# A change to a kernel

A Trainium2 kernel in raw Bass. Each change is traced through the code before it is run; then its result is given, and at the end why.

## The inputs

From the reference program:

~~~python
D_MODEL = 1024
BATCH = 1
SEQ = 512
DEPTH = 1
DEC_BATCH = 1
DEC_SEQ = 32
PAST_LEN = 512
CHUNK = 64
D_LRU = 1024
LRU_BLOCKS = 16
LRU_BW = D_LRU // LRU_BLOCKS
LRU_C = 8.0
CONV_W = 4
M_HEADS = 4
M_HD = 256
D_M = M_HEADS * M_HD
CONV_CH = D_LRU + 2 * D_M
IN_COLS = CONV_CH + 2 * D_M + 2 * M_HEADS + 2 * D_MODEL
N_GROUPS = 4
EXP_PER_GROUP = 4
N_EXPERTS = N_GROUPS * EXP_PER_GROUP
TOP_K_IN_GROUP = 2
D_EXPERT = 512
EPS = 1e-6
kernel_name = "hawk_mlstm_hmoe_streaming_step"
~~~

The reference program's inputs, by name, type and shape:

~~~text
x_prompt: float32 [1, 512, 1024]
x_sample: float32 [1, 32, 1024]
state_conv: float32 [1, 1, 3, 3072]
state_lru: float32 [1, 1, 1024]
state_mlstm_C: float32 [1, 1, 4, 256, 256]
state_mlstm_n: float32 [1, 1, 4, 256]
state_mlstm_m: float32 [1, 1, 4]
g_mix: float32 [1, 1024]
w_in: float32 [1, 1024, 7176]
b_igate: float32 [1, 4]
b_fgate: float32 [1, 4]
conv_w: float32 [1, 4, 3072]
conv_b: float32 [1, 3072]
lru_wr: float32 [1, 16, 64, 64]
lru_br: float32 [1, 1024]
lru_wi: float32 [1, 16, 64, 64]
lru_bi: float32 [1, 1024]
lru_lambda: float32 [1, 1024]
m_gn: float32 [1, 1024]
w_pa: float32 [1, 1024, 1024]
w_pb: float32 [1, 1024, 1024]
w_out: float32 [1, 1024, 1024]
g_ffn: float32 [1, 1024]
w_group: float32 [1, 1024, 4]
b_group: float32 [1, 4]
w_erouter: float32 [1, 4, 1024, 4]
b_erouter: float32 [1, 4, 4]
w_gate: float32 [1, 16, 1024, 512]
w_up: float32 [1, 16, 1024, 512]
w_down: float32 [1, 16, 512, 1024]
g_final: float32 [1024]
~~~

## The kernel

This version passes the check below. Parts that the changes do not touch are left out, as marked.

~~~python
from contextlib import ExitStack, contextmanager
import concourse.bass as bass
from concourse import mybir
P = 128
F32 = mybir.dt.float32
F32R = mybir.dt.float32r
BF16 = mybir.dt.bfloat16
I32 = mybir.dt.int32
U32 = mybir.dt.uint32
ALU = mybir.AluOpType
ACT = mybir.ActivationFunctionType
AX = mybir.AxisListType
ds = bass.ds
class Steps:
    def __init__(self, eng, sem):
        self.eng, self.sem, self.base, self.n = eng, sem, 0, 0
    def do(self, ins):
        self.n += 1
        ins.then_inc(self.sem, 1)
    def wait(self):
        self.eng.wait_ge(self.sem, self.base + self.n)
    def link(self, ins):
        self.do(ins)
        self.wait()
    @contextmanager
    def loop(self, count, per, start=0):
        base = self.base + self.n
        with self.eng.Fori(start, start + count) as i:
            self.base, self.n = i * per + (base - start * per), 0
            yield i
        assert self.n == per, f"{self.n} steps in the body, not {per}"
        self.base, self.n = base + count * per, 0
# ... lines 33 to 37 left out
):
    D = x_prompt.shape[2]
    LP, LS = x_prompt.shape[1], x_sample.shape[1]
    N = LP + LS
    HB = N // 2
    KT = D // P
    JP = LP // P
    J = JP + 1
# ... lines 46 to 54 left out
    NG, EG = w_erouter.shape[1], w_erouter.shape[3]
    NE, F = w_gate.shape[1], w_gate.shape[3]
    FT = F // P
    NR = NG + NG * EG
# ... lines 59 to 65 stand in the diff
    win = w_in[0].rearrange("(k p) n -> p k n", p=P)
    wpa = w_pa[0].rearrange("(k p) n -> p k n", p=P)
    wpb = w_pb[0].rearrange("(k p) n -> p k n", p=P)
    wout = w_out[0].rearrange("(k p) n -> p k n", p=P)
# ... lines 70 to 84 left out
    with ExitStack() as ctx:
        def sem(name):
            return ctx.enter_context(nc.semaphore(name))
        def dram(name, shape, dt):
# ... lines 89 to 95 stand in the diff
        def cut(name, n):
            cuts[name] = size[0]
            size[0] += -(-n // 8) * 8
        for name, n in (
            ("xh", KT * N), ("xl", KT * N), ("xpad", P - LS), ("w", RS * 2 * KT * P),
# ... lines 101 to 107 left out
            ("small", 96), ("sig", 2 * N), ("counts", NE + EXTRA + 2 + P),
        ):
            cut(name, n)
        base = -(-nc.sbuf_base // 32) * 32
        rounded = ctx.enter_context(nc.sbuf_tensor("MEM_R", [P, size[0]], F32R))
        plain = nc.alloc_sbuf_tensor_at("MEM", [P, size[0]], F32, offset=base)
        def source(tensor, name, *dims, plus=0):
# ... lines 115 to 117 left out
            v = nc.alloc_sbuf_tensor_at(tensor, [P, n], F32, offset=base + 4 * (cuts[name] + plus))[:, :]
            return v if len(dims) == 1 else v.rearrange("p (a b) -> p a b", a=dims[0])
        def at(name, *dims, plus=0, mem=plain):
# ... lines 121 to 123 left out
            v = mem[:, cuts[name] + plus:cuts[name] + plus + n]
# ... lines 125 to 138 left out
        xh, xl = parts("xh", KT, N)
        xflat = [at("xh", KT * N + P - LS, plus=m * KT * N, mem=rounded) for m in range(2)]
# ... lines 141 to 143 left out
        assert cuts["en"] == cuts["mb"] + H * N
# ... lines 145 to 173 left out
        row = {n: at("tmp", N, plus=m * N)[0:H] for m, n in enumerate(["i", "lf", "b"])}
        f_rows, f_abs = (at("tmp", N, plus=m * N)[32:32 + H] for m in range(2))
        row |= {n: at("og", N, plus=m * N)[0:H] for m, n in enumerate(["g", "M"])}
        row |= {n: at("v", N, plus=m * N)[0:H] for m, n in enumerate(["mt", "t1"])}
        row |= {n: at("rs", N, plus=m * N)[0:H] for m, n in enumerate(["wk", "ex"])}
        inter_row = at("nout", LS)[0:H]
        mout = at("small", 2, plus=0)[0:H]
        b_i, m0 = (at("small", 1, plus=2 + m)[0:H] for m in range(2))
        b_f = at("small", 1, plus=4)[32:32 + H]
        eps = at("small", 1, plus=6)
        warm = at("small", 1, plus=64)
        ssq = at("small", J, plus=8)
        rstd = at("small", J, plus=14)
        newt = at("small", J, plus=48)
        cl = at("small", KT, plus=20)
        ltmp = at("small", KT, plus=28)
        neg_last = at("small", 2, plus=36)[0:H]
        x_junk = at("en", D)
        x2_junk = at("rs", D // 2)
        zeros = at("my", D, plus=(KT - 2) * N)
# ... lines 194 to 205 left out
        assert cuts["qs"] + KT * 2 * LS <= cuts["ident"]
        late0 = 4 * KT * N - 2 * H * N
        sig2 = [at("sig", N, plus=m * N) for m in range(2)]
        mrg_in = [source(f"MERGED{m}", "q", N, plus=late0 + m * N) for m in range(2)]
        assert cuts["q"] + late0 + 2 * N <= cuts["ident"]
        x2 = at("xh", J, D)
        gffn = at("xh", D, plus=J * D)
        gfin = at("xh", D, plus=J * D + D)
        wr = at("xh", KT, NR, plus=J * D + 2 * D)
        brt = at("xh", NR, plus=J * D + 2 * D + KT * NR)
        CH = MC * F
        raw_at = [cuts["mb"] + c * CH for c in range(6)]
        split_at = [cuts["w"] + c * 2 * CH for c in range(4)] + [raw_at[5] + CH + m * 2 * CH for m in range(2)]
        rows_at, tail_at = split_at[3] + 2 * CH - cuts["w"], split_at[5] + 2 * CH - cuts["w"]
        assert cuts["w"] + rows_at + 2 * KT * P + F <= raw_at[0] and cuts["w"] + tail_at + F <= cuts["ident"]
        chunk_dims = [(MC, F)] * 4 + [(FT // 2, D)] * 2
        moe_hl = [parts("w", *dims, plus=a - cuts["w"]) for a, dims in zip(split_at, chunk_dims)]
        moe_raw = [source(f"CHUNK{c}", "w", *dims, plus=raw_at[c] - cuts["w"]) for c, dims in enumerate(chunk_dims)]
        at0 = split_at[4] - cuts["q"]
        def late(plus, *dims, mem=plain):
            return at("q", *dims, plus=at0 + plus, mem=mem)
        assert cuts["q"] + at0 + J * D + 2 * D + 2 * N <= cuts["ident"]
        T = late(0, J, D)
        tT = late(J * D, 2, D)
        o = [J * D + 2 * D + KT * NR + NR]
        def small(*dims):
            n = 1
            for d in dims:
                n *= d
            got = at("xh", *dims, plus=o[0])
            o[0] += n
            assert o[0] <= cuts["w"] - cuts["xh"], o[0]
# ... lines 238 to 244 stand in the diff
        A12, tp12 = small(2, J, NE), small(2, J, NE)
        ne, ext, xex, xin = small(NE), small(NE), small(NE), small(NE)
        ssqp, half_ms = small(J, 2), small(J)
        tot = small(1)
        ioe = small(EXTRA)
        cmp8 = small(EXTRA, NE)
        te = small(TAB)
        tok_in, tok_first = small(J), small(J)
        io_tab, io_rank = at("counts", TAB), at("counts", P, plus=TAB)
        NX = TAB - NE
        bf_words = nc.alloc_sbuf_tensor_at("AT", [P, 2 * 2 * N], BF16, offset=base + 4 * (cuts["q"] + at0 + J * D + 2 * D))
        at_rank = [bf_words[:, m * J * P:(m + 1) * J * P].rearrange("p (j n) -> p j n", j=J) for m in range(2)]
        bf0 = 2 * J * P
        at_tile = bf_words[:, bf0:bf0 + 4 * J * NE].rearrange("p (m j n) -> p m j n", m=2, j=J)
        at_extra = bf_words[:, bf0:bf0 + 4 * J * NX].rearrange("p (m j n) -> p m j n", m=2, j=J)
        bf0 += 4 * J * NE
        ones_b, tri_b = bf_words[:, bf0:bf0 + P], bf_words[:, bf0 + P:bf0 + 2 * P]
# ... lines 262 to 274 stand in the diff
        hid = at("w", F, plus=rows_at + 2 * KT * P)
        sg = at("w", F, plus=tail_at)
        hidT = parts("xh", FT, P, plus=J * D)
        yt = at("sig", D)
        idcur = at("small", 2, plus=60).bitcast(U32)
        assert cuts["v1"] + D <= cuts["cols"] and cuts["sig"] + D <= cuts["counts"]
        ya, yb = at("w", J, D), at("w", J, D, plus=J * D)
        last_hl = [parts("w", FT // 2, D, plus=a - cuts["w"]) for a in split_at[0:2]]
# ... lines 283 to 285 left out
        assert 4 * D <= 2 * CH and 2 * N <= CH
        fin = x2
        PJ = ctx.enter_context(nc.psum_tensor("PJ", [P, 4, 512], F32))
        MS = ctx.enter_context(nc.psum_tensor("MS", [P, 2, 512], F32))
        NM = ctx.enter_context(nc.psum_tensor("NM", [P, 2, 512], F32))
# ... lines 291 to 295 left out
        small_out, rows_zeroed, waits_passed = sem("small_out"), sem("rows_zeroed"), sem("waits_passed")
        ms_full, ms_free, pj_full, pj_free = sem("ms_full"), sem("ms_free"), sem("pj_full"), sem("pj_free")
        nm_full, nm_free = sem("nm_full"), sem("nm_free")
        steps_v, steps_a, steps_p = sem("steps_v"), sem("steps_a"), sem("steps_p")
# ... lines 300 to 319 left out
        choices_ready, cum_done, places_ready, slots_done, route_ready = (
            sem(n) for n in ("choices_ready", "cum_done", "places_ready", "slots_done", "route_ready"))
        chunk_in, chunk_hi, chunk_lo, chunk_used = (
            [sem(f"chunk_{what}{c}") for c in range(6)] for what in ("in", "hi", "lo", "used"))
        xg_in, xT_full, xT_hi, xgT_ready = sem("xg_in"), sem("xT_full"), sem("xT_hi"), sem("xgT_ready")
# ... lines 325 to 331 stand in the diff
            sem(n) for n in ("sum_ready", "sum_squares", "fin_root", "fin_out"))
        fin_ready = [sem(f"fin_ready{j}") for j in range(J)]
        rows_of = [P] * JP + [LS]
        CONSTS, LATE_CONSTS = [0], [0]
        NCONST, NLATE = 12, 13
        ORDER = [JP] + list(range(JP))
        HALF = D // 2
# ... lines 339 to 345 left out
        def tok(j):
            return slice(P * j, P * j + rows_of[j])
        def part_a(hd):
            return PJ_A0 if isinstance(hd, int) and hd == 0 else hd * PJ_HEAD + (PJ_LOOP - PJ_HEAD)
# ... lines 350 to 363 left out
        def out_bank(j):
            return PJ[0:rows_of[j], j, :] if j < JP else NM[0:rows_of[j], 1, :]
        out_low = NM[LS:2 * LS, 1, :]
        def await_step(eng, semaphore, value):
            eng.wait_ge(semaphore, value)
            eng.sem_inc(waits_passed, 1)
        def three_passes(pe, out, w, x, first, last):
            for n, (a, b) in enumerate(THREE):
# ... lines 372 to 375 left out
        def _(sp):
            def group(cols, w_slot):
                sp.dma_start(raw[w_slot], win[:, :, cols]).then_inc(raw_in[w_slot], 16)
            for j in range(J):
                src = x_prompt[0, tok(j), :] if j < JP else x_sample[0]
                sp.dma_start(x_in[0:rows_of[j], j, :], src).then_inc(x_in_landed[j], 16)
# ... lines 382 to 398 left out
            def load_group(hd, g, wait=True):
                if wait:
                    await_step(sp, pj_full, group_used(hd, g - RS) if g >= RS else group_used(hd - 1, g - RS + NGR))
                group(ds(GROUPS[g] + hd * CT * P, P), g % RS)
            def load_gates(hd):
                for m, w in enumerate((lru_wr, lru_wi)):
# ... lines 405 to 412 left out
            def store_state(hd, evicted=14):
                await_step(sp, ms_free, hd * MS_HEAD + (MS_PRE + 2 + evicted))
                for m, (dC, dn) in enumerate(((p_C, p_n), (s_C, s_n))):
# ... lines 416 to 418 left out
                load_group(0, g, wait=False)
            sp.wait_ge(consts, NCONST)
            load_gates(0)
            load_state(0)
# ... lines 423 to 429 stand in the diff
                load_group(0, g)
            for g in range(RS - 2):
                load_group(1, g)
            def head_loads(hd, ahead):
                for g in range(RS - 2, NGR):
                    load_group(hd, g)
                    if g == RS - 1:
                        await_step(sp, pj_full, hd * PJ_HEAD + (PJ_B0 - PJ_HEAD + 10))
# ... lines 438 to 461 left out
            def mix_loads(n):
                for m in (1, 2, 3):
                    await_step(sp, mix_full, n * 4 + (m - 3))
                    load_mix(n, m)
            for m in (1, 2, 3):
                await_step(sp, mix_full, m + 1 + (m == 3))
# ... lines 468 to 470 left out
            with sp.Fori(2, NCT2 - 1) as n:
                mix_loads(n)
                await_step(sp, mix_full, n * 4 + 1)
# ... lines 474 to 501 left out
            def loads(cs, tile, e):
                for c in cs:
                    await_step(sp, chunk_lo[c], tile)
# ... lines 505 to 510 left out
            last = sp.value_load(last_i[0:1, 0:1], min_val=NE - 1, max_val=TILES - 1)
            with sp.Fori(2, TILES) as i:
                with sp.If(i + 1 < last):
                    e_next = sp.value_load(te_i[0:1, ds(i + 1, 1)], min_val=0, max_val=NE - 1)
# ... lines 515 to 518 left out
            for j in ORDER:
                sp.wait_ge(fin_ready[j], 1)
                dst = y_prompt[0, P * j:P * (j + 1), :] if j < JP else y_sample[0]
                sp.dma_start(dst, fin[0:rows_of[j], j, :]).then_inc(fin_out, 16)
            sp.wait_ge(fin_out, 16 * J)
        @block.gpsimd
        def _(pool):
# ... lines 526 to 544 left out
            const(pool.affine_select(out=tri, in_=ones, compare_op=ALU.is_gt, fill=0.0, base=0,
                                     pattern=[[1, P]], channel_multiplier=-1))
            const(pool.affine_select(out=sel, in_=sel, compare_op=ALU.is_equal, fill=0.0, base=0,
                                     pattern=[[1, H], [0, P]], channel_multiplier=-1))
            def low(w, slot):
                await_step(pool, hi_done, w + 1)
                hi, lo = hl[slot]
                tt(lo, raw[slot], hi.bitcast(F32), ALU.subtract).then_inc(lo_done, 1)
            def low_group(hd, g):
                low(hd * NGR + (1 + g), g % RS)
            def masks(hd):
                for j in range(J):
                    await_step(pool, dexp_ready, hd * J + (j + 1))
                    d = dp[:, j, P * j:P * j + P] if j < JP else dp[0:LS, j, 0:LS]
                    pool.affine_select(out=d, in_=d, compare_op=ALU.is_ge, fill=0.0, base=0,
                                       pattern=[[1, rows_of[j]]], channel_multiplier=-1).then_inc(masked, 1)
            pool.wait_ge(rows_scanned, 1)
            for m, dst in enumerate((p_m, s_m)):
# ... lines 563 to 574 left out
            for m, half in enumerate(halves):
                pool.wait_ge(branch_hi, 1 + m)
                tt(branch[0][1][:, half], lru_y[:, half], branch[0][0][:, half].bitcast(F32), ALU.subtract).then_inc(branch_split[0], 1)
# ... lines 578 to 585 left out
            def count(out, pattern, mult=0):
                late_const(pool.iota(out, pattern=pattern, base=0, channel_multiplier=mult, allow_small_or_imprecise_dtypes=True))
            pool.wait_ge(mix_full, 4 * NCT2)
            count(io4, [[0, J], [1, NG]])
            count(ioe, [[1, EXTRA]])
            count(te, [[1, TAB]])
            count(tok_in, [[0, J]], 1)
            count(tok_first, [[P, J]])
            count(io_tab, [[1, TAB]])
# ... lines 595 to 600 left out
            for x in (tok_in, tok_first):
                late_const(pool.affine_select(out=x, in_=x, compare_op=ALU.is_ge, fill=0.0, base=N - 1,
# ... lines 603 to 611 left out
            for u, j in enumerate(ORDER):
                pool.wait_ge(t_ready, u + 1)
                pool.dma_start(t_dram[tok(j), :], T[0:rows_of[j], j, :]).then_inc(t_out, 16)
            def gather_rows(index):
                pool.indirect_dma_start(out=xg, out_offset=None, in_=t_dram,
                                        in_offset=bass.IndirectOffsetOnAxis(ap=index, axis=0)).then_inc(xg_in, 16)
            def gather(col):
                pool.tensor_copy(idcur[:, 0:1], ids[:, ds(col, 1)]).then_inc(steps_p, 1)
                await_step(pool, steps_p, col - 1)
# ... lines 621 to 623 left out
            gather_rows(ids[:, 0:1])
            pool.wait_ge(xT_full, 1)
            gather_rows(ids[:, 1:2])
            def stage(i):
# ... lines 628 to 649 stand in the diff
                    n = rows_of[j]
                    if m:
                        pool.wait_ge(ya_in[j], 16)
                    pool.indirect_dma_start(out=x2[0:n, j, :], out_offset=None, in_=y_dram,
                                            in_offset=bass.IndirectOffsetOnAxis(ap=slot_i[0:n, m, j:j + 1], axis=0),
# ... lines 655 to 657 left out
        def _(act):
# ... lines 659 to 663 left out
            for batch in X_BATCHES:
                for j in batch:
                    n = rows_of[j]
                    act.wait_ge(x_in_landed[j], 16)
                    st.link(act.activation(x_junk[0:n], x_in[0:n, j, :], ACT.Square, accum_out=ssq[0:n, j:j + 1]))
# ... lines 669 to 676 left out
            for j in range(J):
                n = rows_of[j]
                for half in range(2):
                    u = 2 * j + half
                    act.wait_ge(ms_full, u + 1)
                    act.copy(xh[:, 4 * half:4 * half + 4, tok(j)], MS[:, half, :].rearrange("p (m n) -> p m n", m=4)[:, :, 0:n])\
# ... lines 683 to 689 left out
            st.link(act.activation(ltmp, lam, ACT.Abs))
            st.link(act.activation(ltmp, ltmp, ACT.Exp, scale=-1.0))
# ... lines 692 to 695 left out
            gates_of = PJ[:, 2:4, 0:HB]
# ... lines 697 to 699 left out
            st.link(act.activation(f_abs, f_rows, ACT.Abs))
            st.link(act.activation(f_abs, f_abs, ACT.Exp, scale=-1.0))
# ... lines 702 to 707 left out
            def pj(u):
                return PJ[:, 2 * (u % 2):2 * (u % 2) + 2, :]
# ... lines 710 to 728 left out
            def squares(hd):
                act.wait_ge(nm_full, hd + 1)
                act.wait_ge(ms_free, hd * MS_HEAD + (MS_PRE + 2 + 11))
                act.activation(sq[:, :, 0:LP], NM[:, :, 0:LP], ACT.Square)
# ... lines 733 to 736 left out
            def second_part(hd, inputs=(4, 5)):
# ... lines 738 to 745 left out
                if isinstance(hd, int) and hd == 0:
# ... lines 747 to 752 left out
                    act.sem_inc(ms_free, 2)
# ... lines 754 to 757 left out
                def gates(c):
                    for m, name in enumerate(("br", "bi")):
# ... lines 760 to 792 left out
            for m, src in enumerate((row["M"], row["ex"])):
# ... lines 794 to 807 left out
            with act.Fori(1, H) as hd:
# ... lines 809 to 814 left out
                weights_exp(hd)
                to_conv(hd, 3)
                high_group(hd, 7)
                sigmoid_qk(hd, 2)
# ... lines 819 to 825 stand in the diff
            def gate(n, m):
                high_mix(n, m + 3)
                act.wait_ge(mix_full, n * 4 + (m + 1))
                if not (isinstance(n, int) and n == 0):
# ... lines 830 to 838 left out
            for m, kts in enumerate(by_head):
# ... lines 840 to 852 left out
            def x2_square(u, half):
                j, cols = ORDER[u], slice(half * HALF, (half + 1) * HALF)
                n = rows_of[j]
# ... lines 856 to 859 left out
            def turned_x2(u, half):
                n = rows_of[ORDER[u]]
# ... lines 862 to 866 left out
            def finish_x2(u):
                j = ORDER[u]
                n = rows_of[j]
# ... lines 870 to 884 left out
            def high_chunk(c, i):
                act.wait_ge(chunk_in[c], i * 16 + 16)
                if not (isinstance(i, int) and i == 0):
# ... lines 888 to 893 left out
                act.wait_ge(xT_full, n)
                act.copy(xgT[0].rearrange("p k n -> p (k n)"), MS.rearrange("p a n -> p (a n)")).then_inc(xT_hi, 1)
            def result(i):
                act.wait_ge(chunk_used[5], i)
# ... lines 898 to 904 stand in the diff
                act.activation(sg, PJ[:, 0, :], ACT.Sigmoid).then_inc(sg_ready, 1)
            def turned_hidden(i):
# ... lines 907 to 913 stand in the diff
            act.activation(dv, dv, ACT.Exp).then_inc(routing_exps, 1)
            act.activation(warm, eps, ACT.Sigmoid)
            high_chunk(0, 1)
            gate(0)
# ... lines 918 to 926 left out
            def stage(i):
                high_chunk(0, i + 1)
                gate(i)
                high_chunk(1, i + 1)
                high_chunk(2, i + 1)
# ... lines 932 to 944 stand in the diff
                    stage(i)
            gate(last)
            for c in (4, 5):
                act.wait_ge(chunk_in[c], last * 16 + 16)
                await_step(act, chunk_used[c - 4], last + 1)
                act.copy(last_hl[c - 4][0], moe_raw[c]).then_inc(chunk_hi[c], 1)
            act.wait_ge(hT_full, last + 1)
            act.copy(last_hT[0].rearrange("p f n -> p (f n)"), NM[:, 0, :]).then_inc(hT_hi, 1)
            act.activation(warm, eps, ACT.Sqrt)
            for c in range(2):
                await_step(act, chunk_lo[c], last + 1)
            act.wait_ge(chunk_used[5], last)
            act.activation(y_hl[0][0], PJ[:, 2:4, :].rearrange("p a n -> p (a n)"), ACT.Copy,
                           scale=slot_w[:, ds(last - 1, 1)]).then_inc(y_hi, 1)
            for half in range(2):
                act.wait_ge(last_full, half + 1)
                act.activation(y_hl[1][0][:, 512 * half:512 * half + 512], PJ[:, half, :], ACT.Copy,
                               scale=slot_w[:, ds(last, 1)]).then_inc(y_hi, 1)
            for group in FIN_SETS:
                for u in group:
                    j = ORDER[u]
                    n = rows_of[j]
# ... lines 967 to 972 left out
        def _(pe):
# ... lines 974 to 979 left out
            def pj(u):
                return PJ[:, 2 * (u % 2):2 * (u % 2) + 2, :]
            pe.wait_ge(gmix_in, 16)
            for half in range(2):
                spread = pe.matmul(NM[:, half, :], ones[0:1, :], gm_row[:, half * HALF:(half + 1) * HALF], start=True, stop=True)
            spread.then_inc(gmix_spread, 1)
            for j in range(J):
                n = rows_of[j]
# ... lines 988 to 1004 left out
            def project(hd, g):
# ... lines 1006 to 1008 left out
                columns(b, g % RS, hd * NGR + (1 + g), (xh, xl), pj_full)
# ... lines 1010 to 1022 left out
            columns(pj(1), RS - 1, 0, (xh, xl), pj_full)
            def second_part(hd):
# ... lines 1025 to 1027 left out
                if isinstance(hd, int) and hd == 0:
                    gate_columns()
                await_step(pe, bd_in, hd * 64 + 64)
# ... lines 1031 to 1158 left out
            def out_pass(u, kt, half):
                j, c = ORDER[u], half * 4 + kt // 2
                cols = slice((kt % 2) * HALF, (kt % 2 + 1) * HALF)
                if j == JP:
                    hi, lo = (hl[out_slot(c)][a].rearrange("p k n -> p (k n)")[:, cols] for a in range(2))
                    if kt == 0:
                        pe.matmul(NM[0:2 * LS, 1, :], merged_s[:, kt, :], hi, start=True, stop=False)
                    ins = pe.matmul(out_bank(j), merged_s[:, kt, 0:LS], lo, start=False, stop=False)
                    if kt:
                        ins = pe.matmul(NM[0:2 * LS, 1, :], merged_s[:, kt, :], hi, start=False, stop=kt == KT - 1)
# ... lines 1169 to 1172 left out
            for kt in range(KT):
                pe.wait_ge(merged_split, kt + 2)
                pe.wait_ge(lo_done, W_OUT + kt // 2 + 1)
                for u in range(J):
                    if kt == 0 and u:
                        pe.wait_ge(mul_done, 2 * (NCT2 - 1) + 1 + (ORDER[u] >= 2))
# ... lines 1179 to 1185 left out
            pe.matmul(NM[:, 0, 0:J * NR], ident, lg.rearrange("p j n -> p (j n)"), start=True, stop=False)
            def turn_x2(u, half):
                j = ORDER[u]
                n = rows_of[j]
# ... lines 1190 to 1196 left out
            def logits(u, half):
                j = ORDER[u]
                n = rows_of[j]
                pe.wait_ge(tT_ready[half], u + 1)
                for kt in range(4 * half, 4 * half + 4):
                    last = pe.matmul(NM[0:n, 0, j * NR:(j + 1) * NR], tT[:, u % 2, kt * P:kt * P + n], wr[:, kt, :],
# ... lines 1203 to 1222 left out
            b = NM[:, 1, 0:(J + 1) * NE]
            pe.matmul(b, tri_b, AA.rearrange("p j e -> p (j e)"), start=True, stop=False)
            for j in range(J):
                n = rows_of[j]
                last = pe.matmul(b[:, (j + 1) * NE:(J + 1) * NE].rearrange("p (j e) -> p j e", e=NE), ones_b[0:n, :],
                                 AA[0:n, j, :].unsqueeze(1).to_broadcast([n, J - j, NE]), start=False, stop=j == J - 1)
            last.then_inc(cum_done, 1)
            for m in range(2):
                pe.wait_ge(places_ready, m + 1)
                for j in range(J):
                    n = rows_of[j]
                    last = pe.matmul(NM[:, 0, 128:128 + 2 * NE], at_rank[m][0:n, j, :], at_tile[0:n, m, j, :],
                                     start=m + j == 0, stop=m == 1 and j == J - 1)
            last.then_inc(slots_done, 1)
            def extra_slots():
                pe.wait_ge(places_ready, 3)
# ... lines 1239 to 1245 stand in the diff
                await_step(pe, xg_in, n * 16)
                for half in range(2):
                    for m in range(4):
                        last = pe.transpose(MS[:, half, P * m:P * m + P], xg[:, (4 * half + m) * P:(4 * half + m + 1) * P], ident)
# ... lines 1250 to 1252 left out
            def gate_up(i):
                pe.wait_ge(xgT_ready, i + 1)
                for c in range(4):
                    pe.wait_ge(chunk_lo[c], i + 1)
                    for m in range(MC):
                        kt = (c % 2) * MC + m
                        last = three_passes(pe, PJ[:, c // 2, :], lambda a: xgT[a][:, kt, :], lambda a: moe_hl[c][a][:, m, :],
# ... lines 1260 to 1267 stand in the diff
                    for half in range(2):
                        for m in range(FT // 2):
                            f = (c % 2) * (FT // 2) + m
                            last = three_passes(pe, PJ[:, 2 + half, :], lambda a: hidT[a][:, f, :],
                                                lambda a: moe_hl[c][a][:, m, half * 512:(half + 1) * 512], f == 0, f == FT - 1)
                    last.then_inc(chunk_used[c], 1)
            def turn_hidden(i):
                pe.wait_ge(hid_ready, i + 1)
                for f in range(FT):
                    last = pe.transpose(NM[:, 0, f * P:(f + 1) * P], hid[:, f * P:(f + 1) * P], ident)
                last.then_inc(hT_full, 1)
            gate_up(0)
            turn_rows(2)
# ... lines 1281 to 1286 stand in the diff
            turn_hidden(1)
            last = pe.value_load(last_i[0:1, 0:1], min_val=NE - 1, max_val=TILES - 1)
            with pe.Fori(2, TILES) as i:
                with pe.If(i < last):
# ... lines 1291 to 1299 left out
            for half in range(2):
                for c in (4, 5):
                    await_step(pe, chunk_lo[c], last + 1)
                    for m in range(FT // 2):
                        f = (c % 2) * (FT // 2) + m
                        done = three_passes(pe, PJ[:, half, :], lambda a: last_hT[a][:, f, :],
                                            lambda a: last_hl[c - 4][a][:, m, half * 512:(half + 1) * 512], f == 0, f == FT - 1)
                done.then_inc(last_full, 1)
            sums = MS, NM, PJ[:, 2:4], PJ[:, 0:2], MS
            def pick_rows(t, u):
                j = ORDER[u]
                n = rows_of[j]
# ... lines 1312 to 1329 left out
        def _(dve):
            st = Steps(dve, steps_v)
            tt, ts, stt = dve.tensor_tensor, dve.tensor_scalar, dve.scalar_tensor_tensor
            dve.sem_inc(ms_free, 2)
            dve.sem_inc(pj_free, 3)
            dve.sem_inc(pj_full, 1)
            dve.sem_inc(nm_free, 1)
            dve.sem_inc(conv_done, 2)
            dve.sem_inc(silu_done, 2)
            dve.sem_inc(head_out, 64)
            dve.sem_inc(merged_split, 1)
# ... lines 1341 to 1343 left out
            def refine(steps, rows, cols):
                r, s, m = rstd[rows, cols], newt[rows, cols], ssq[rows, cols]
                steps.link(dve.reciprocal(r, r))
                steps.link(ts(m, m, 1.0 / D, EPS, ALU.mult, ALU.add))
                steps.link(tt(s, r, r, ALU.mult))
                steps.link(tt(s, s, m, ALU.mult))
                steps.link(ts(s, s, -0.5, 1.5, ALU.mult, ALU.add))
                steps.link(tt(r, r, s, ALU.mult))
            def normalise(j):
                n = rows_of[j]
                x = x_in[0:n, j, :].rearrange("p (a n) -> p a n", a=2)
                stt(x, x, rstd[0:n, j:j + 1], NM[0:n, :, :], ALU.mult, ALU.mult).then_inc(xn_ready, 1)
            def rest_of_x(j):
                n = rows_of[j]
                for half in range(2):
                    dve.wait_ge(xh_ready, 2 * j + half + 1)
                    x = MS[:, half, :].rearrange("p (m n) -> p m n", m=4)[:, :, 0:n]
                    tt(xl[:, 4 * half:4 * half + 4, tok(j)], x, xh[:, 4 * half:4 * half + 4, tok(j)].bitcast(F32), ALU.subtract)\
                        .then_inc(x_split, 1)
                    dve.wait_ge(x_split, 2 * j + half + 1)
                    dve.sem_inc(ms_free, 1)
# ... lines 1365 to 1384 left out
            dve.sem_inc(v_turned, 1)
            dve.wait_ge(hi_done, 1)
            tt(hl[RS - 1][1], raw[RS - 1], hl[RS - 1][0].bitcast(F32), ALU.subtract).then_inc(lo_done, 1)
# ... lines 1388 to 1390 left out
            for g in range(3):
                dve.wait_ge(hi_done, 2 + g)
                tt(hl[g][1], raw[g], hl[g][0].bitcast(F32), ALU.subtract).then_inc(lo_done, 1)
# ... lines 1394 to 1415 left out
            def low(w, slot):
                await_step(dve, hi_done, w + 1)
                tt(hl[slot][1], raw[slot], hl[slot][0].bitcast(F32), ALU.subtract).then_inc(lo_done, 1)
            def distances(hd):
                for j in range(J):
                    n = rows_of[j]
                    d, m = (dp[:, j, P * j:LP], slice(P * j, LP)) if j < JP else (dp[0:n, j, 0:LS], slice(LP, N))
                    ts(d, line(Mb[0:n, ds(hd, 1), m]), gcol[0:n, j, ds(hd, 1)], 0.0, ALU.subtract, ALU.max).then_inc(dist_ready, 1)
                for c in range(CT):
                    st.do(ts(n0rep[:, c, :], ones, v2t[:, ds(hd * CT + (V2C["n0"] + c), 1)], None, ALU.mult))
            def conv(hd, t):
# ... lines 1427 to 1438 left out
                for tap in range(1, TAPS):
                    ins = stt(dst, buf[:, tap:tap + LN_], cw[tap], dst, ALU.mult, ALU.add)
                    st.link(ins) if tap < TAPS - 1 else ins.then_inc(conv_done, 1)
            def silu(hd, s):
# ... lines 1443 to 1446 left out
                else:
                    stt(x, x, float(HD) ** -0.5, bsig[:, s % 2, :], ALU.mult, ALU.mult).then_inc(silu_done, 1)
            def lru(hd, c):
# ... lines 1450 to 1452 left out
                stt(r, r, 1.0, tmp[:, 3, :], ALU.add, ALU.mult).then_inc(poly_ready, 1)
# ... lines 1454 to 1583 left out
            def gated(n, m, products):
# ... lines 1585 to 1588 left out
                tt(dst, PJ[:, 2 * m:2 * m + 2, 0:HB], xv, ALU.mult).then_inc(mul_done, 1)
            dve.wait_ge(my_done, H)
            gated(0, 0, 3)
            for m, kts in enumerate(by_head):
                dve.wait_ge(branch_hi, 3 + m)
                tt(branch[1][1][:, kts], m_y[:, kts], branch[1][0][:, kts].bitcast(F32), ALU.subtract).then_inc(branch_split[1], 1)
            dve.wait_ge(head_out, 64 * H + 64)
            gated(0, 1, 5)
            def merge(n):
# ... lines 1598 to 1606 left out
                dve.sem_inc(merged_split, 1)
# ... lines 1608 to 1618 left out
            dve.sem_inc(ms_free, 1)
            dve.wait_ge(late_in, 16 * (5 + NG))
            tt(wr, wr, gffc.unsqueeze(2).to_broadcast([P, KT, NR]), ALU.mult).then_inc(gw_ready, 1)
# ... lines 1622 to 1643 left out
            for u in range(J):
                j = ORDER[u]
                n = rows_of[j]
# ... lines 1647 to 1654 left out
                st.link(dve.reciprocal(r_, r_))
                st.link(tt(s_, r_, r_, ALU.mult))
                st.link(tt(s_, s_, m_, ALU.mult))
                st.link(ts(s_, s_, -0.5, 1.5, ALU.mult, ALU.add))
# ... lines 1659 to 1663 left out
            def low_chunk(c, i):
                dve.wait_ge(chunk_hi[c], i + 1)
                tt(moe_hl[c][1], moe_raw[c], moe_hl[c][0].bitcast(F32), ALU.subtract).then_inc(chunk_lo[c], 1)
            st.wait()
            L = st.link
            def spread(x, n):
                return x.unsqueeze(2).to_broadcast([P, J, n])
            def first_max(x, best, onehot, index):
                L(dve.tensor_reduce(best, x, AX.X, ALU.max))
                L(tt(onehot, x, spread(best, NG), ALU.is_lt))
                L(stt(onehot, onehot, 64.0, io4, ALU.mult, ALU.add))
                L(dve.tensor_reduce(index, onehot, AX.X, ALU.min))
                L(tt(onehot, io4, spread(index, NG), ALU.is_equal))
            gl = lg[:, :, 0:NG]
            first_max(gl, gmax, ohg, gidx)
            eg = lg[:, :, NG:NR].rearrange("p j (g e) -> p j g e", g=NG)
            L(tt(chosen, eg, ohg.unsqueeze(3).to_broadcast([P, J, NG, EG]), ALU.mult))
            L(dve.tensor_reduce(es, chosen.rearrange("p j g e -> p j e g"), AX.X, ALU.add))
            for m in range(2):
                first_max(es, v12[:, m, :], ohe[:, m], i12[:, m, :])
                if m == 0:
                    L(stt(es, ohe[:, 0], -3.0e38, es, ALU.mult, ALU.add))
            for m in range(2):
                st.do(tt(A12[:, m].rearrange("p j (g e) -> p j g e", g=NG), ohg.unsqueeze(3).to_broadcast([P, J, NG, EG]),
                         ohe[:, m].unsqueeze(2).to_broadcast([P, J, NG, EG]), ALU.mult))
            st.wait()
            tt(AA[:, 0:J, :], A12[:, 0], A12[:, 1], ALU.add).then_inc(choices_ready, 1)
            def spread2(x, n):
                return x.unsqueeze(3).to_broadcast([P, 2, J, n])
            def token(x, n):
                return x.unsqueeze(1).unsqueeze(3).to_broadcast([P, 2, J, n])
            for m, x in enumerate((tok_in, tok_first)):
                st.do(tt(at_tile[:, :, :, m * NE:(m + 1) * NE], A12, token(x, NE), ALU.mult))
            ior = io_rank.unsqueeze(1).to_broadcast([P, J, P])
            dve.wait_ge(cum_done, 1)
            cum = NM[:, 1, 0:J * NE].rearrange("p (j e) -> p j e", j=J).unsqueeze(1).to_broadcast([P, 2, J, NE])
            L(tt(tp12, cum, A12, ALU.mult))
            L(dve.tensor_reduce(r12, tp12, AX.X, ALU.add))
            for m in range(2):
                tt(at_rank[m], ior, spread(r12[:, m, :], P), ALU.is_equal).then_inc(places_ready, 1)
            st.do(dve.tensor_copy(ne, NM[:, 1, J * NE:(J + 1) * NE]))
            st.do(tt(t4, gl, spread(gmax, NG), ALU.subtract))
            tt(dv, v12[:, 1, :], v12[:, 0, :], ALU.subtract).then_inc(gaps_ready, 1)
            dve.wait_ge(slots_done, 1)
            L(dve.tensor_copy(tp12[:, 0, 0, :], NM[:, 0, 128 + NE:128 + 2 * NE]))
            L(tt(ids[:, 0:NE], NM[:, 0, 128:128 + NE], tp12[:, 0, 0, :], ALU.add))
            dve.sem_inc(route_ready, 1)
            def extra_tiles():
                L(ts(ext, ne, float(P) + 0.5, None, ALU.is_gt))
                for m in range(2, J):
                    L(stt(ext, ne, float(P * m) + 0.5, ext, ALU.is_gt, ALU.add))
                L(dve.tensor_tensor_scan(xin, ones[:, 0:NE], ext, 0.0, ALU.mult, ALU.add))
                st.do(ts(tot, xin[:, NE - 1:NE], float(NE - 1), None, ALU.add))
                L(tt(xex, xin, ext, ALU.subtract))
                st.do(dve.tensor_copy(last_i, tot))
                st.do(stt(e12, gidx.unsqueeze(1).to_broadcast([P, 2, J]), float(EG), i12, ALU.mult, ALU.add))
                st.do(ts(q12, r12, float(P) - 0.5, None, ALU.is_gt))
                L(tt(tp12, A12, xex.unsqueeze(1).unsqueeze(1).to_broadcast([P, 2, J, NE]), ALU.mult))
                L(dve.tensor_reduce(x12, tp12, AX.X, ALU.add))
                for n in range(2, J):
                    L(stt(q12, r12, float(P * n) - 0.5, q12, ALU.is_gt, ALU.add))
                st.do(stt(r12, q12, -float(P), r12, ALU.mult, ALU.add))
                st.do(ts(a12, q12, 0.5, None, ALU.is_gt))
                L(stt(t12, x12, float(NE - 1), q12, ALU.add, ALU.add))
                L(tt(t12, t12, e12, ALU.subtract))
# ... lines 1729 to 1754 stand in the diff
                L(tt(ids[:, NE:TAB], PJ[:, 2, 0:NX], tp12[:, 0, 0, 0:NX], ALU.add))
                dve.sem_inc(extra_ready, 1)
            def choice_weights():
                dve.wait_ge(routing_exps, 2)
                L(dve.tensor_reduce(pg, t4, AX.X, ALU.add))
                L(dve.reciprocal(pg, pg))
                L(ts(w1, dv, 1.0, None, ALU.add))
                L(dve.reciprocal(w1, w1))
                L(tt(w1, w1, pg, ALU.mult))
                tt(w2, w1, dv, ALU.mult).then_inc(weights_ready, 1)
            def rest_of_rows(n):
                dve.wait_ge(xT_hi, n)
                tt(line(xgT[1]), line(MS), line(xgT[0]).bitcast(F32), ALU.subtract).then_inc(xgT_ready, 1)
            def gate(i):
                dve.wait_ge(sg_ready, i + 1)
                tt(sg, PJ[:, 0, :], sg, ALU.mult).then_inc(gs_ready, 1)
            def hidden(i):
                dve.wait_ge(gs_ready, i + 1)
                dve.wait_ge(chunk_used[3], i + 1)
                tt(hid, PJ[:, 1, :], sg, ALU.mult).then_inc(hid_ready, 1)
            def rest_of_hidden(i):
                dve.wait_ge(hT_hi, i + 1)
                tt(line(hidT[1]), NM[:, 0, :], line(hidT[0]).bitcast(F32), ALU.subtract).then_inc(hidT_ready, 1)
# ... lines 1778 to 1782 left out
            low_chunk(3, 0)
            choice_weights()
            gate(0)
            low_chunk(0, 1)
# ... lines 1787 to 1793 stand in the diff
            low_chunk(3, 1)
# ... lines 1795 to 1800 stand in the diff
                low_chunk(1, i + 1)
                low_chunk(2, i + 1)
                hidden(i)
                rest_of_rows(i + 2)
# ... lines 1805 to 1810 left out
            last = dve.value_load(last_i[0:1, 0:1], min_val=NE - 1, max_val=TILES - 1)
# ... lines 1812 to 1814 left out
            def low_last(c):
                dve.wait_ge(chunk_hi[c], last + 1)
                tt(last_hl[c - 4][1], moe_raw[c], last_hl[c - 4][0].bitcast(F32), ALU.subtract).then_inc(chunk_lo[c], 1)
# ... lines 1818 to 1822 left out
            tt(line(last_hT[1]), NM[:, 0, :], line(last_hT[0]).bitcast(F32), ALU.subtract).then_inc(hidT_ready, 1)
# ... lines 1824 to 1827 left out
            for t in range(2):
                for j in range(J):
                    ins = ts(pick[:, t, tok(j)], io_rank[:, 0:rows_of[j]], sel_id[:, t:t + 1], -float(P * j), ALU.subtract, ALU.is_equal)
                    fv.do(ins)
            fv.wait()
            dve.sem_inc(pick_operands, 1)
            def rest_of_y(t, out, cols):
# ... lines 1835 to 1841 stand in the diff
            sums = MS, NM, PJ[:, 2:4], PJ[:, 0:2], MS
            def add_rows(u):
                j = ORDER[u]
                n = rows_of[j]
# ... lines 1846 to 1849 left out
            def finish(g):
                dve.wait_ge(fin_root, g + 1)
                refine(fv, slice(0, P), slice(FIN_SETS[g][0], FIN_SETS[g][-1] + 1))
                for u in FIN_SETS[g]:
                    j = ORDER[u]
                    n = rows_of[j]
                    stt(fin[0:n, j, :], fin[0:n, j, :], rstd[0:n, u:u + 1], gfin[0:n], ALU.mult, ALU.mult).then_inc(fin_ready[j], 1)
# ... lines 1857 to 1867 left out
def kernel(**inputs):
# ... lines 1869 to 1878 left out
    for i, shape in enumerate(_OUTS):
# ... lines 1880 to 1883 left out
~~~

## The check

Each version is built for the chip and then run in the instruction-level simulator with its race detector on. The run must end, and the outputs must be finite and agree with the reference within bounds. A version can fail by a data race, a semaphore race, a deadlock, NaN or inf, wrong values, a read of memory that it has not written, or a refusal by the build. The simulator fills memory that was never written with NaN and refuses most reads of bytes that still belong to an earlier tile.

## Change 1, to the kernel above

~~~diff
--- before.py
+++ after.py
@@ -59,7 +59,6 @@
     EXTRA = (2 * N) // P
     TILES = NE + EXTRA
     TAB = TILES + 2
-    WT = 32
     EPS = 1e-6
     LRU_C = 8.0
     assert HB * 2 == N and HB <= 512 and CT == 2 and EG == NG
@@ -89,7 +88,6 @@
             return nc.dram_tensor(name, shape, dt, kind="Internal").ap()
         t_dram = dram("t_rows", [N, D], F32)
         y_dram = dram("expert_rows", [TILES * P + 1, D], F32)
-        w_dram = dram("slot_weights", [P * WT, 1], F32)
         rows_dram = dram("gate_rows", [2 * H * N + H * LS], F32)
         size = [0]
         cuts = {}
@@ -238,7 +236,9 @@
             return got
         gffc = v2t[:, V2C["gffn"]:V2C["gffn"] + KT]
         lg, chosen = small(J, NR), small(J, NG, EG)
-        gmax, gidx, pg, w1, w2, dv = (small(J) for _ in range(6))
+        gmax, gidx, pg, dv = (small(J) for _ in range(4))
+        w12 = small(2, J)
+        w1, w2 = w12[:, 0], w12[:, 1]
         v12, i12, e12, r12, x12, q12, t12, a12 = (small(2, J) for _ in range(8))
         t4, ohg, io4, es = small(J, NG), small(J, NG), small(J, NG), small(J, EG)
         ohe = small(2, J, EG)
@@ -262,13 +262,20 @@
         bf0 += 2 * P
         AA = bf_words[:, bf0:bf0 + (J + 1) * NE].rearrange("p (j n) -> p j n", j=J + 1)
         assert bf0 + (J + 1) * NE <= 2 * 2 * N and NX <= NE
-        is_extra = late(J * D, 2, J, NX)
         slot_i = small(2, J).bitcast(U32)
         te_i = small(TAB).bitcast(I32)
         last_i = small(1).bitcast(I32)
-        w_at = small(2, J).bitcast(U32)
-        slot_w = small(WT)
+        slot_w = small(TAB)
         sel_id = small(2)
+        is_tile = small(2, J, TAB)
+        w_left = small(2, J)
+        small(-o[0] % 8)
+        w_third = nc.alloc_sbuf_tensor_at("W3", [P, 6 * J], BF16, offset=base + 4 * (cuts["xh"] + o[0])).rearrange("p (k m j) -> p k m j", k=3, m=2)
+        small(3 * J)
+        s_words = nc.alloc_sbuf_tensor_at("SB", [P, 4 * N], BF16, offset=base + 4 * cuts["sig"])
+        at_place = s_words[:, 0:2 * J * P].rearrange("p (m j n) -> p m j n", m=2, j=J)
+        at_weight = s_words[:, 2 * J * P:2 * J * (P + 3 * TAB)].rearrange("p (m j k t) -> p m j k t", m=2, j=J, k=3)
+        assert 2 * J * (P + 3 * TAB) <= 4 * N
         ids = small(TAB).bitcast(U32)
         xg = at("v1", D)
         xgT = parts("w", KT, P, plus=rows_at)
@@ -325,7 +332,7 @@
         sg_ready, gs_ready, hid_ready, hT_full, hT_hi, hidT_ready = (
             sem(n) for n in ("sg_ready", "gs_ready", "hid_ready", "hT_full", "hT_hi", "hidT_ready"))
         y_ready, y_out, last_full = sem("y_ready"), sem("y_out"), sem("last_full")
-        weights_ready, w_moved = sem("weights_ready"), sem("w_moved")
+        weights_ready, w_split = sem("weights_ready"), sem("w_split")
         y_hi, pick_operands = sem("y_hi"), sem("pick_operands")
         ya_in = [sem(f"ya_in{j}") for j in range(J)]
         sum_ready, sum_squares, fin_root, fin_out = (
@@ -423,7 +430,6 @@
             for m in range(NE - 2, TILES):
                 sp.dma_start(y_dram[m * P:(m + 1) * P, :], zeros).then_inc(rows_zeroed, 16)
             sp.dma_start(y_dram[TILES * P:TILES * P + 1, :], zeros[0:1]).then_inc(rows_zeroed, 16)
-            sp.dma_start(w_dram.rearrange("(p t) a -> p (t a)", p=P), zeros[:, 0:WT]).then_inc(rows_zeroed, 16)
             sp.wait_ge(pj_full, PJ_A0)
             load_group(0, RS - 1, wait=False)
             for g in range(RS, NGR):
@@ -628,22 +634,27 @@
                 await_step(pool, xT_full, i + 2)
                 gather(i + 2)
             stage(0)
-            pool.wait_ge(rows_zeroed, 16 * (EXTRA + 4))
+            pool.wait_ge(weights_ready, 1)
+            pool.tensor_copy(w_third[:, 0], w12).then_inc(w_split, 1)
+            pool.wait_ge(w_split, 1)
+            tt(w_left, w12, w_third[:, 0], ALU.subtract).then_inc(w_split, 1)
+            pool.wait_ge(w_split, 2)
+            pool.tensor_copy(w_third[:, 1], w_left).then_inc(w_split, 1)
+            pool.wait_ge(w_split, 3)
+            tt(w_left, w_left, w_third[:, 1], ALU.subtract).then_inc(w_split, 1)
+            pool.wait_ge(w_split, 4)
+            pool.tensor_copy(w_third[:, 2], w_left).then_inc(w_split, 1)
+            pool.wait_ge(w_split, 5)
             pool.wait_ge(weights_ready, 2)
-            for j in ORDER:
-                n = rows_of[j]
-                for m, w in enumerate((w1, w2)):
-                    pool.indirect_dma_start(out=w_dram, out_offset=bass.IndirectOffsetOnAxis(ap=w_at[0:n, m, j:j + 1], axis=0),
-                                            in_=w[0:n, j:j + 1], in_offset=None).then_inc(w_moved, 16)
+            for k in range(3):
+                tt(at_weight[:, :, :, k, :], is_tile, w_third[:, k].unsqueeze(3).to_broadcast([P, 2, J, TAB]), ALU.mult).then_inc(w_split, 1)
             stage(1)
-            pool.wait_ge(w_moved, 16 * 2 * J)
-            pool.dma_start(slot_w, w_dram.rearrange("(p t) a -> p (t a)", p=P)).then_inc(w_moved, 16)
             pool.wait_ge(extra_ready, 1)
             last = pool.value_load(last_i[0:1, 0:1], min_val=NE - 1, max_val=TILES - 1)
             with pool.Fori(2, TILES) as i:
                 with pool.If(i < last):
                     stage(i)
-            pool.wait_ge(weights_ready, 3)
+            pool.wait_ge(weights_ready, 4)
             await_step(pool, y_out, last * 16)
             for m in range(2):
                 for j in ORDER:
@@ -819,7 +830,7 @@
                 head_root(hd - 1)
                 to_conv(hd, 4)
                 sigmoid_qk(hd, 3)
-                act.wait_ge(rows_zeroed, 16 * (EXTRA + 4))
+                act.wait_ge(rows_zeroed, 16 * (EXTRA + 3))
                 second_part(hd, (5,))
             def high_mix(n, m):
                 high(m % 4, mix_landed(n + m // 4, m % 4))
@@ -898,7 +909,7 @@
                 await_step(act, y_out, i * 16)
                 act.activation(yt, PJ[:, 2:4, :].rearrange("p a n -> p (a n)"), ACT.Copy,
                                scale=slot_w[:, ds(i - 1, 1)]).then_inc(y_ready, 1)
-                act.wait_ge(y_ready, i + 1)
+                act.wait_ge(y_ready, i)
                 act.dma_start(y_dram[ds(i * P - P, P), :], yt).then_inc(y_out, 16)
             def gate(i):
                 act.wait_ge(chunk_used[1], i + 1)
@@ -907,7 +918,6 @@
                 act.wait_ge(hT_full, i + 1)
                 act.copy(hidT[0].rearrange("p f n -> p (f n)"), NM[:, 0, :]).then_inc(hT_hi, 1)
             act.sem_inc(y_out, 16)
-            act.sem_inc(y_ready, 1)
             turned_rows(1)
             act.wait_ge(gaps_ready, 1)
             act.activation(t4, t4, ACT.Exp).then_inc(routing_exps, 1)
@@ -932,13 +942,12 @@
                 turned_rows(i + 2)
                 high_chunk(3, i + 1)
                 high_chunk(4, i)
-                if not isinstance(i, int):
-                    result(i)
+                if isinstance(i, int):
+                    act.wait_ge(weights_ready, 3)
+                result(i)
                 turned_hidden(i)
                 high_chunk(5, i)
             stage(1)
-            act.wait_ge(w_moved, 16 * (2 * J + 1))
-            result(1)
             last = act.value_load(last_i[0:1, 0:1], min_val=NE - 1, max_val=TILES - 1)
             with act.Fori(2, TILES) as i:
                 with act.If(i < last):
@@ -1239,7 +1248,15 @@
                 for m in range(2):
                     for j in range(J):
                         n = rows_of[j]
-                        last = pe.matmul(PJ[:, 2, 0:2 * NX], at_rank[m][0:n, j, :], at_extra[0:n, m, j, :],
+                        last = pe.matmul(PJ[:, 2, 0:2 * NX], at_place[0:n, m, j, :], at_extra[0:n, m, j, :],
+                                         start=m + j == 0, stop=m == 1 and j == J - 1)
+                last.then_inc(slots_done, 1)
+            def slot_weights():
+                pe.wait_ge(w_split, 8)
+                for m in range(2):
+                    for j in range(J):
+                        n = rows_of[j]
+                        last = pe.matmul(NM[:, 1, 0:3 * TAB], at_place[0:n, m, j, :], at_weight[0:n, m, j].rearrange("p k t -> p (k t)"),
                                          start=m + j == 0, stop=m == 1 and j == J - 1)
                 last.then_inc(slots_done, 1)
             def turn_rows(n):
@@ -1260,8 +1277,6 @@
                                             kt == 0, kt == KT - 1)
                     last.then_inc(chunk_used[c], 1)
             def down(i, chunks=(4, 5)):
-                if not isinstance(i, int):
-                    await_step(pe, y_ready, i)
                 pe.wait_ge(hidT_ready, i)
                 for c in chunks:
                     pe.wait_ge(chunk_lo[c], i)
@@ -1281,6 +1296,7 @@
             turn_hidden(0)
             extra_slots()
             gate_up(1)
+            slot_weights()
             turn_rows(3)
             pe.wait_ge(extra_ready, 1)
             down(1)
@@ -1729,26 +1745,27 @@
                 L(tt(t12, t12, a12, ALU.mult))
                 L(tt(t12, t12, e12, ALU.add))
             def extra_places():
-                iox = io_tab[:, NE:TAB].unsqueeze(1).unsqueeze(1).to_broadcast([P, 2, J, NX])
+                iox = io_tab.unsqueeze(1).unsqueeze(1).to_broadcast([P, 2, J, TAB])
                 st.do(tt(cmp8, xin.unsqueeze(1).to_broadcast([P, EXTRA, NE]), ioe.unsqueeze(2).to_broadcast([P, EXTRA, NE]), ALU.is_le))
-                L(tt(is_extra, iox, spread2(t12, NX), ALU.is_equal))
+                L(tt(is_tile, iox, spread2(t12, TAB), ALU.is_equal))
+                dve.sem_inc(weights_ready, 1)
                 st.do(dve.tensor_reduce(te[:, NE:TILES], cmp8, AX.X, ALU.add))
                 for m in range(2):
-                    st.do(tt(at_rank[m], ior, spread(r12[:, m, :], P), ALU.is_equal))
-                    st.do(tt(at_extra[:, :, :, m * NX:(m + 1) * NX], is_extra, token((tok_in, tok_first)[m], NX), ALU.mult))
+                    st.do(tt(at_place[:, m], ior, spread(r12[:, m, :], P), ALU.is_equal))
+                    st.do(tt(at_extra[:, :, :, m * NX:(m + 1) * NX], is_tile[:, :, :, NE:TAB], token((tok_in, tok_first)[m], NX), ALU.mult))
                 st.wait()
                 dve.sem_inc(places_ready, 1)
                 L(ts(te, te, float(NE - 1), None, ALU.min))
                 st.do(dve.tensor_copy(te_i, te))
-            def weight_places():
-                L(stt(x12, r12, float(WT), t12, ALU.mult, ALU.add))
-                dve.tensor_copy(w_at, x12).then_inc(weights_ready, 1)
             def base_places():
                 L(stt(a12, t12, float(P), r12, ALU.mult, ALU.add))
                 L(ts(q12, t12, tot, -1.5, ALU.subtract, ALU.is_lt))
                 L(stt(a12, a12, -float(TILES * P), q12, ALU.add, ALU.mult))
                 L(ts(a12, a12, float(TILES * P), None, ALU.add))
                 dve.tensor_copy(slot_i, a12).then_inc(weights_ready, 1)
+            def place_weights():
+                dve.wait_ge(slots_done, 3)
+                dve.tensor_reduce(slot_w, NM[:, 1, 0:3 * TAB].rearrange("p (k t) -> p t k", k=3), AX.X, ALU.add).then_inc(weights_ready, 1)
             def extra_rows():
                 dve.wait_ge(slots_done, 2)
                 L(dve.tensor_copy(tp12[:, 0, 0, 0:NX], PJ[:, 2, NX:2 * NX]))
@@ -1787,7 +1804,6 @@
             extra_places()
             hidden(0)
             rest_of_rows(2)
-            weight_places()
             low_chunk(1, 1)
             low_chunk(2, 1)
             extra_rows()
@@ -1795,6 +1811,7 @@
             rest_of_hidden(0)
             low_chunk(4, 0)
             low_chunk(5, 0)
+            place_weights()
             def stage(i):
                 low_chunk(0, i + 1)
                 gate(i)
@@ -1835,7 +1852,6 @@
                 tt_in = PJ[:, 2:4, :].rearrange("p a n -> p (a n)") if t == 0 else PJ[:, cols.start // 512, :]
                 stt(y_hl[t][1][:, cols], tt_in, slot_w[:, ds(last + (t - 1), 1)], y_hl[t][0][:, cols].bitcast(F32),
                     ALU.mult, ALU.subtract).then_inc(pick_operands, 1)
-            dve.wait_ge(w_moved, 16 * (2 * J + 1))
             for n, (t, cols) in enumerate(((0, slice(0, D)), (1, slice(0, HALF)), (1, slice(HALF, D)))):
                 dve.wait_ge(y_hi, n + 1)
                 rest_of_y(t, n, cols)
~~~

### Trace

Step 1. Hunks in order.
- `WT` and `w_dram` go.
- `w1`, `w2` become halves of `w12 = small(2, J)`.
- `is_extra`, `w_at` go. `slot_w` shrinks to `TAB`. `is_tile`, `w_left` and bf16 `w_third` (W3) join the `xh` region. `at_place` and `at_weight` are bf16 views (SB) over `sig`.
- `w_moved` becomes `w_split`.
- SP loses one zeroing DMA.
- Pool: indirect DMAs become three-part splitting and three products; the final wait becomes `weights_ready` 4.
- ACT: `rows_zeroed` target falls by 16, `y_ready` loses its initial 1, and `result(1)` moves inside `stage(1)`.
- PE: `extra_slots` reads `at_place`, `slot_weights` writes `NM[:, 1, 0:3*TAB]`, and `down` loses its `y_ready` wait.
- DVE: `extra_places` widens to `TAB` and increments `weights_ready`; `weight_places` goes; `place_weights` comes; the `w_moved` wait goes.

Step 2. Space. N = 544, J = 5, NE = 16, EXTRA = 8, TAB = 26, NX = 10, NR = 20. `o` starts at 5120 + 2048 + 160 + 20 = 7348. The limit `cuts["w"] - cuts["xh"]` is 2*4352 + 96 = 8800 words. Up to `ohe` come 410 words; `A12`/`tp12` make 730, the four NE rows 794, `ssqp`/`half_ms` 809, `tot` 810, `ioe` 818, `cmp8` 946, `te` 972, the tokens 982, `slot_i` 992, `te_i` 1018, `last_i` 1019, `slot_w` 1045, `sel_id` 1047, `is_tile` 1307, `w_left` 1317. That is word 8665. `small(-o[0] % 8)` asks for 7, not an empty slice, giving 8672. W3 takes 15 words (30 bf16), `ids` 26, ending at 8713. The assert holds. The tail crosses into the 96-word `xpad`, an operand of the earlier projections; these writes come in routing, after `x2` already replaced `xh`.

Step 3. SB: 2*5*(128 + 78) = 2060 bf16 against 4N = 2176, so its assert holds. W3 calls `.rearrange` on the handle itself; `MS.rearrange("p a n -> p (a n)")` shows a handle taking that call.

Step 4. Does `yt = at("sig", D)` overwrite SB while it is needed? `yt` covers bf16 0..2047, all of `at_place` and most of `at_weight`. The first write is `result(1)`, behind `act.wait_ge(weights_ready, 3)`. Suspicion: which increment is the third? `choice_weights` gives 1, `extra_places` gives 2. `base_places` has an unseen call site. The old Pool wait for 2 was meant for `weight_places`, so in the old order `base_places` followed it; the printed DVE calls from there to `def stage` do not contain it, so it comes after `place_weights`. Then 3 is `place_weights`, which waits `slots_done` 3, after both PE readers of `at_place`. The overwrite is ordered, and `slot_w` is written before its first ACT read.

Step 5. Pool's chain. `weights_ready` 1 is attached to the `w2` product, and `w1` was linked before it. Each split waits `w_split` 1 to 5 before the next. `weights_ready` 2 follows the linked `is_tile`; the sequencer increment comes after a wait on the completed producer. Three products make 8, the count in `pe.wait_ge(w_split, 8)`. Operands are in SBUF, so Pool has no PSUM access. Slice `at_weight[:, :, :, k, :]` is [P, 2, J, TAB], matching both inputs. `io_tab` is filled whole by `count(io_tab, [[1, TAB]])`.

Step 6. `slot_weights`. Stationary [n,128], moving [n,78], out 78 fp32 columns of NM bank 1. The first matmul has K = 128, M = 128 and start true, so, by the Trainium skill's PSUM page, it clears the bits of all four quadrants in that bank. The earlier user of bank 1 is `cum`; DVE copied `ne` from it before `extra_places`, and `w_split` 8 carries that order. `turn_hidden` uses bank 0. Bank 1 is read by `place_weights` after `slots_done` 3; later PE row sums into NM need `pick_operands`, which comes after it.

Step 7. Values. Old code stored a weight at row `r12*WT + t12`, read as `slot_w[p, t]`. The new product sums (rank == r12)*(tile == t12)*w over tokens and choices: the same cell, one contribution, zeros elsewhere. The order `m` matches `w12`. Three bf16 parts carry about 24 bits, products with 0 or 1 are exact, and the reduce over k in view `p t k` is fp32. `at_place` uses the reduced `r12`, as the rewritten `at_rank` did.

Step 8. The removed `await_step(pe, y_ready, i)`: what keeps `down(2)` off `PJ[:, 2:4]` while `result(1)` reads? `result(1)` contains `act.wait_ge(y_ready, 1)`, then ACT reaches `turned_hidden(1)`, giving `hT_hi` 2; DVE's `rest_of_hidden(1)` gives `hidT_ready` 2, and `down(2)` waits `hidT_ready` 2. For a middle trip, i = 9, `result(8)` precedes `turned_hidden(8)` likewise. At the end, `result(last - 1)` precedes the hidden turn that the last down-projection needs. The chain replaces the wait on every trip. `extra_ready` still guards `down(1)` against `PJ[:, 2]`.

Step 9. `y_ready` counts: `result(1)` raises it to 1 and waits 1; `result(i)` waits i. Starting from zero, they agree. `y_out` keeps its initial 16.

Step 10. Deadlock around trip 1. PE: `extra_slots`, `gate_up(1)`, `slot_weights`, `turn_rows(3)`, `down(1)`. Pool does its splits after `stage(0)`, which needs `xT_full` 2 from the earlier `turn_rows(2)`; only `stage(1)` needs `turn_rows(3)`. DVE delivers `low_chunk(3, 1)` and `rest_of_rows(2)` before `place_weights`, so `gate_up(1)` does not wait behind it. ACT's wait for 3 follows `turned_rows(3)`, `high_chunk(3, 2)` and `high_chunk(4, 1)`, and DVE's `place_weights` needs none of these. `turn_hidden(1)` needs DVE `gate(1)` and `hidden(1)`, fed by ACT's `gate(1)`, earlier in the stage. No cycle appears.

Step 11. `rows_zeroed`: m from 14 to 23 is 10 DMAs, plus the single row, 11 = EXTRA + 3. Pool's removed wait on it is covered: ACT waited for it before storing rows, and Pool awaits `y_out` before its gathers. Pool's final 4 is `base_places`, writer of `slot_i`.

Step 12. DVE's dropped `w_moved` wait: `rest_of_y` reads `slot_w`, written by DVE. The Trainium skill says AWS's compiler treats a same-engine read after write as needing a semaphore. `dve.wait_ge(y_hi, n + 1)` supplies it, because ACT's `y_hi` work follows ACT's `weights_ready` 3.

Step 13. Weighing. No fault was found in the printed lines. The riskiest access is `yt` over SB, closed by `act.wait_ge(weights_ready, 3)` with `place_weights` waiting `slots_done` 3; the second is PJ reuse, closed by `hidT_ready`. Residual doubt lies in the unseen call site of `base_places` and other omitted lines. The forecast is that the version passes.

Verdict before the run: it passes the check (chance of passing: 86 in 100).

### Result

The version passed the check. It also gave the right result on a Trainium2 chip.

## Why change 1 passed

A near version failed with a data race:

~~~text
RaceCondition: Single-core race (core 0)
READ(W3_66) without proper synchronization with prior op WRITE(W3_66) which is Pool instruction #140, but this READ is only synchronized with Pool instructions through #138.
Prior Instruction I-857 :  PL TensorCopy wait:S[weights_ready]>=1 out=[dt.bfloat16@W3_66_set:[[30, 128], [1, 10]]] in=[dt.float32@MEM_49_set+7548:[[52704, 128], [1, 10]]]  update:S[steps_p]++1
Current Instruction I-859 :  PL TensorTensor wait:S[steps_p]>=1 out=[dt.float32@MEM_49_set+8655:[[52704, 128], [1, 10]]] in=[dt.float32@MEM_49_set+7548:[[52704, 128], [1, 10]], dt.bfloat16@W3_66_set:[[30, 128], [1, 10]]] op=AluOpType.subtract  update:S[steps_p]++1
~~~

From that version to this one:

~~~diff
--- before.py
+++ after.py
@@ -636,9 +636,14 @@
             stage(0)
             pool.wait_ge(weights_ready, 1)
-            st.link(pool.tensor_copy(w_third[:, 0], w12))
-            st.link(tt(w_left, w12, w_third[:, 0], ALU.subtract))
-            st.link(pool.tensor_copy(w_third[:, 1], w_left))
-            st.link(tt(w_left, w_left, w_third[:, 1], ALU.subtract))
-            st.link(pool.tensor_copy(w_third[:, 2], w_left))
+            pool.tensor_copy(w_third[:, 0], w12).then_inc(w_split, 1)
+            pool.wait_ge(w_split, 1)
+            tt(w_left, w12, w_third[:, 0], ALU.subtract).then_inc(w_split, 1)
+            pool.wait_ge(w_split, 2)
+            pool.tensor_copy(w_third[:, 1], w_left).then_inc(w_split, 1)
+            pool.wait_ge(w_split, 3)
+            tt(w_left, w_left, w_third[:, 1], ALU.subtract).then_inc(w_split, 1)
+            pool.wait_ge(w_split, 4)
+            pool.tensor_copy(w_third[:, 2], w_left).then_inc(w_split, 1)
+            pool.wait_ge(w_split, 5)
             pool.wait_ge(weights_ready, 2)
             for k in range(3):
@@ -1248,5 +1253,5 @@
                 last.then_inc(slots_done, 1)
             def slot_weights():
-                pe.wait_ge(w_split, 3)
+                pe.wait_ge(w_split, 8)
                 for m in range(2):
                     for j in range(J):
~~~

The easiest place to break is Pool's five-step bf16 split, where every instruction after the first reads what the one before wrote. `pool.tensor_copy(w_third[:, 0], w12).then_inc(w_split, 1)` followed by `pool.wait_ge(w_split, 1)` keeps it right: at that point only the copy can have raised `w_split`. The waits run 1 to 5; three products make 8, which PE awaits.

The near version linked these steps on `steps_p`. Its message shows I-857 updating `steps_p` and I-859 waiting only for `steps_p` >= 1. Just before, `stage(0)` runs `gather(2)`, whose `pool.tensor_copy(idcur[:, 0:1], ids[:, ds(col, 1)]).then_inc(steps_p, 1)` had already brought it to 1 (`await_step(pool, steps_p, col - 1)`, also 1). So the wait was met without the copy, and the read of W3 was ordered only through #138, not #140. That the gather's increment met it follows from the code; the message names the pair but not that increment. Its `MEM` offsets 7548 and 8655 are `w12` and `w_left`.

The deciding rule, from the message and the code: a wait that is to order a same-engine read after a write must not be one that other increments can meet before the producer has completed. The near version on a chip: not run.

The trace in hindsight. The forecast was right. Step 5 decided it by following `w_split` from 1 to 5 and then to 8; it did not remark that a semaphore shared with `gather` would have failed there. Steps 4, 8 and 12 close the other large risks: `yt` over SB, the removed `y_ready` wait, and the dropped `w_moved` wait.

Step 2 recounts to 8665, 8672 and 8713 against 8800; the message's 8655 for `w_left` agrees. Step 4 rests on the left-out call of `base_places`, step 6 on left-out PE lines that use `pick_operands`, and step 2 partly on left-out lines for `x2`. The pass and the correct chip result fit all three assumptions but do not show those lines.

To carry over. When a change adds a chain of dependent Pool instructions, check that each wait's count cannot already have been reached through another user of the same semaphore, such as a gather helper that increments it directly.
